# A change to a kernel

A Trainium2 kernel in raw Bass for eight cores. Each change is traced through the code before it is run; then its result is given, and at the end why.

## The inputs

From the reference program:

~~~python
D_MODEL = 1024
BATCH = 4
SEQ = 8192
DEPTH = 1
HEAD_DIM = 64
ATTN_HEADS = 8
KV_HEADS = 2
Q_PER_KV = ATTN_HEADS // KV_HEADS
WINDOW = 128
BLOCK = 128
ATTN_WIDTH = ATTN_HEADS * HEAD_DIM
KV_WIDTH = KV_HEADS * HEAD_DIM
POOL_WINDOWS = (2, 4, 8, 16)
POOL_GROUPS = len(POOL_WINDOWS)
POOL_WIDTH = D_MODEL - ATTN_WIDTH
POOL_GROUP_DIM = POOL_WIDTH // POOL_GROUPS
MIX_WIDTH = ATTN_WIDTH + POOL_WIDTH
IN_WIDTH = ATTN_WIDTH + 2 * KV_WIDTH + POOL_WIDTH
D_FF = ((8 * D_MODEL // 3 + 127) // 128) * 128
N_MOD = 9
ALPHA = (2.0 * DEPTH) ** 0.25
BETA = (8.0 * DEPTH) ** -0.25
LN_EPS = 1e-5
NEG_INF = -1e30
kernel_name = "hybrid_swa_sink_pool_macaron_deepnorm_adaln"
def setup_inputs(seed: int = 0) -> dict:
    key = jax.random.key(seed)
    ks = jax.random.split(key, 24)
    L, D, F = DEPTH, D_MODEL, D_FF
    nrm = lambda k, shape, s: jax.random.normal(k, shape, jnp.float32) * s
    col_scale = jnp.concatenate([
        jnp.ones((ATTN_WIDTH + KV_WIDTH,), jnp.float32),
        jnp.full((KV_WIDTH + POOL_WIDTH,), BETA, jnp.float32)])
    return {
        "x": nrm(ks[0], (BATCH, SEQ, D), 1.0),
        "c": nrm(ks[1], (BATCH, D), 1.0),
        "w_ada": nrm(ks[2], (L, D, N_MOD * D), 0.5 * D ** -0.5),
        "b_ada": nrm(ks[3], (L, N_MOD * D), 0.02),
        "ffn1_w_gate": nrm(ks[4], (L, D, F), D ** -0.5),
        "ffn1_w_up": nrm(ks[5], (L, D, F), BETA * D ** -0.5),
        "ffn1_w_down": nrm(ks[6], (L, F, D), BETA * F ** -0.5),
        "ln1_g": 1.0 + nrm(ks[7], (L, D), 0.02),
        "ln1_b": nrm(ks[8], (L, D), 0.02),
        "w_in": nrm(ks[9], (L, D, IN_WIDTH), D ** -0.5) * col_scale,
        "attn_sinks": nrm(ks[10], (L, ATTN_HEADS), 0.5),
        "pool_w_mix": nrm(ks[11], (L, POOL_GROUPS, POOL_GROUP_DIM, POOL_GROUP_DIM), POOL_GROUP_DIM ** -0.5),
        "pool_scale": 1.0 + nrm(ks[12], (L, POOL_WIDTH), 0.1),
        "w_out": nrm(ks[13], (L, MIX_WIDTH, D), BETA * MIX_WIDTH ** -0.5),
        "ln2_g": 1.0 + nrm(ks[14], (L, D), 0.02),
        "ln2_b": nrm(ks[15], (L, D), 0.02),
        "ffn2_w_gate": nrm(ks[16], (L, D, F), D ** -0.5),
        "ffn2_w_up": nrm(ks[17], (L, D, F), BETA * D ** -0.5),
        "ffn2_w_down": nrm(ks[18], (L, F, D), BETA * F ** -0.5),
        "ln3_g": 1.0 + nrm(ks[19], (L, D), 0.02),
        "ln3_b": nrm(ks[20], (L, D), 0.02),
    }
~~~

## The kernel

This version passes the check below. Parts that the changes do not touch are left out, as marked.

~~~python
import numpy as np
import ml_dtypes
from collections import deque
from contextlib import ExitStack
import concourse.bass as bass
import concourse.mybir as mybir
from concourse.bass_utils import run_bass_kernel_spmd
F32 = mybir.dt.float32
BF16 = mybir.dt.bfloat16
ALU = mybir.AluOpType
AF = mybir.ActivationFunctionType
D = 1024
FF = 2816
NFC = 22
SEQ = 8192
NOWN = 32
NBLK = 33
TOK_OWN = 4096
ALPHA = 2.0 ** 0.25
LN_EPS = 1e-5
EPS_POST = LN_EPS / (ALPHA * ALPHA)
POOL_WINDOWS = (2, 4, 8, 16)
ENG = ("pe", "act", "dve", "pool", "sp")
PG = 2048
NPAGE = 33
GSC = (0.5 / ALPHA, 1.0 / ALPHA, 0.5 / ALPHA)
class Buf:
    def __init__(self, name):
        self.name = name
        self.last_w = None
        self.readers = {}
        self.overlaps = []
def tie(a, b):
    a.overlaps.append(b)
    b.overlaps.append(a)
class Prog:
    def __init__(self, nc, es):
        self.nc = nc
        self.es = es
        self.sems = {e: es.enter_context(nc.semaphore("s_" + e)) for e in ENG}
        self.cnt = {e: 0 for e in ENG}
        self.dcnt = {}
        self.q = {e: [] for e in ENG}
        self.waited = {e: {} for e in ENG}
    def sem(self, name):
        self.sems[name] = self.es.enter_context(self.nc.semaphore(name))
        self.dcnt[name] = 0
        return name
    def op(self, eng, fn, reads=(), writes=(), dma=None, waits=()):
        need = {}
        def add(ev):
            if ev is not None and need.get(ev[0], 0) < ev[1]:
                need[ev[0]] = ev[1]
        for b in reads:
            add(b.last_w)
        for b in writes:
            for o in [b] + b.overlaps:
                add(o.last_w)
                for ev in o.readers.items():
                    add(ev)
        for ev in waits:
            add(ev)
        wl = []
        for k, v in need.items():
            if k == eng == "pe":
                continue
            if self.waited[eng].get(k, 0) >= v:
                continue
            self.waited[eng][k] = v
            wl.append((k, v))
        if dma is not None:
            self.dcnt[dma] += 16
            ev = (dma, self.dcnt[dma])
        else:
            self.cnt[eng] += 1
            ev = (eng, self.cnt[eng])
        self.q[eng].append((wl, fn, ev))
        for b in reads:
            if b.readers.get(ev[0], 0) < ev[1]:
                b.readers[ev[0]] = ev[1]
        for b in writes:
            b.last_w = ev
            b.readers = {}
        return ev
    def flush(self, block):
        qs, sems = self.q, self.sems
        def mk(eng):
            def body(e):
                for wl, fn, ev in qs[eng]:
                    for k, v in wl:
                        e.wait_ge(sems[k], v)
                    fn(e).then_inc(sems[ev[0]], 1 if ev[0] in ENG else 16)
            return body
# ... lines 94 to 98 left out
class Ring:
    def __init__(self, P, name, tiles):
        self.t = tiles
        self.B = [Buf(f"{name}{i}") for i in range(len(tiles))]
        self.ld = [P.sem(f"l_{name}{i}") for i in range(len(tiles))]
        self.st = [P.sem(f"t_{name}{i}") for i in range(len(tiles))]
        self.free = deque(range(len(tiles)))
class Banks:
    def __init__(self):
        self.busy = [False] * 8
        self.stamp = [0] * 8
        self.clock = 0
        self.B = [Buf(f"ps{i}") for i in range(8)]
# ... lines 112 to 125 left out
    def free(self, b, n):
        self.clock += 1
        for i in range(b, b + n):
            self.busy[i] = False
            self.stamp[i] = self.clock
def build_program():
    nc = bass.Bass("TRN2", target_bir_lowering=False)
    def din(name, shape, dt=F32):
        return nc.dram_tensor(name, list(shape), dt, kind="ExternalInput").ap()
    x_c = din("x_c", [NBLK, 128, D])
# ... lines 136 to 149 left out
    out_c = nc.dram_tensor("out_c", [NOWN, 128, D], F32, kind="ExternalOutput").ap()
    scr_x1 = nc.dram_tensor("scr_x1", [NBLK, 128, D], F32).ap()
    scr_x2 = nc.dram_tensor("scr_x2", [NOWN, 128, D], F32).ap()
    scr_n = [nc.dram_tensor(f"scr_n{i}", [NBLK, 128, D], BF16).ap() for i in range(3)]
    scr_g = [nc.dram_tensor(f"scr_g{i}", [1, D], F32).ap() for i in range(3)]
    with ExitStack() as es:
        P = Prog(nc, es)
        def sb(name, shape, dt=F32):
            return es.enter_context(nc.sbuf_tensor("t_" + name, list(shape), dt))
        W = sb("W", [128, NPAGE * PG], BF16)
# ... lines 160 to 162 left out
        xs_t = [sb(f"xs{i}", [128, D]) for i in range(5)]
# ... lines 164 to 175 left out
        ss = sb("ss", [128, 4, 4])
        stt = sb("stt", [128, 8, 2, 6])
        mhalf = sb("mhalf", [128, 1])
# ... lines 179 to 181 left out
        ps = es.enter_context(nc.psum_tensor("ps", [128, 8, 512], F32))
        aT = aTt[:].rearrange("p (f n) -> p f n", n=512)
        n_t = [nn[:, i * D:(i + 1) * D] for i in range(3)]
# ... lines 185 to 188 left out
        xs = Ring(P, "xs", xs_t)
        nr = Ring(P, "n", n_t)
        s_na = [P.sem(f"d_na{i}") for i in range(3)]
        s_nn = P.sem("d_nn")
# ... lines 193 to 199 left out
        B_ss = [Buf(f"ss{i}") for i in range(4)]
# ... lines 201 to 205 left out
        def bp(b, n=1):
            return bk.B[b:b + n]
        def pair(b):
            return ps[:, b:b + 2, :].rearrange("p a n -> p (a n)")
        B_x1 = [Buf(f"x1_{i}") for i in range(NBLK)]
        B_n = [[Buf(f"n{a}_{i}") for i in range(NBLK)] for a in range(3)]
        B_x2 = [Buf(f"x2_{i}") for i in range(NOWN)]
        B_none, B_ones = Buf("none"), Buf("ones")
        LNP = [(lng0, B_lng, s_lng, lnb0, B_lnb, s_lnb), (crow, B_crow, s_crow, gate, B_gate, s_gate),
               (lng0, B_lng, s_lng, lnb0, B_lnb, s_lnb)]
        AO = 5120
# ... lines 217 to 228 left out
        def region(name, lo, hi):
            b = Buf(name)
            for f in range(NFC):
                if f * 512 < hi and lo < (f + 1) * 512:
                    tie(b, B_aT[f])
            return b
        def inpage(name, *pages):
            b = Buf(name)
            for p in pages:
                tie(b, B_page[p])
            return b
# ... lines 240 to 261 left out
        H = [hT[:], aTt[:, 0:4096].rearrange("p (k n) -> p k n", n=512), n_t[2].rearrange("p (k n) -> p k n", n=128)]
        B_H = [[Buf(f"hT{i}") for i in range(8)], [region(f"hB{i}", i * 512, (i + 1) * 512) for i in range(8)], [nr.B[2]] * 8]
        s_H = [[P.sem(f"d_h{i}{q}") for q in range(2)] for i in range(3)]
        lanes = {"post": deque(), "pre": deque(), "w": deque()}
        def tick(n=1):
            for _ in range(n):
                for q in lanes.values():
                    while q:
                        try:
                            next(q[0])
                            break
                        except StopIteration:
                            q.popleft()
        def finish_lane(*names):
            while any(lanes[k] for k in names):
                tick()
        def take(ring):
            while not ring.free:
                tick()
            return ring.free.popleft()
        def gtake(ring):
            while not ring.free:
                yield
            return ring.free.popleft()
        ctr = {"sg": 0, "pre": 0, "post": 0}
        def nxt(k, n):
            v = ctr[k] % n
            ctr[k] += 1
            return v
        def stat_slot(lane):
            return nxt(lane, 4) + (4 if lane == "pre" else 0)
        def load(dst, src, buf, sem, eng="sp", reads=(), waits=()):
            return P.op(eng, lambda e: e.dma_start(out=dst, in_=src), reads=reads, writes=[buf], dma=sem, waits=waits)
        def load_ln(i, both=(0, 1)):
            g, Bg, sg_, b, Bb, sb_ = LNP[i]
            if 0 in both:
                load(g[:], lng_d[i].partition_broadcast(128), Bg, sg_)
            if 1 in both:
                load(b[:], lnb_d[i].partition_broadcast(128), Bb, sb_)
        def gu_page(f, fc):
            return fc if f == 0 else (11 + fc if fc < 8 else 14 + fc if fc < 19 else fc)
        def dn_page(f, fc):
            return 22 + fc // 2 if f == 0 else fc // 2
        def dn_off(f, fc):
            return (22 * PG if f == 0 else 0) + fc * D
        def cast_gu(f, fc, waits=()):
            p = gu_page(f, fc)
            P.op("pool", lambda e: e.dma_start(out=W[:, p * PG:(p + 1) * PG], in_=wgu_d[f][fc]), writes=[B_page[p]],
                 dma=s_page[p], waits=waits)
        def cast_dn(f, i):
            p = dn_page(f, 2 * i)
            P.op("pool", lambda e: e.dma_start(out=W[:, p * PG:(p + 1) * PG].rearrange("p (c n) -> p c n", n=D),
                                               in_=wdn_d[f][2 * i:2 * i + 2].rearrange("c p n -> p c n")),
                 writes=[B_page[p]], dma=s_page[p])
        def xs_load(src, B_src, waits=()):
            k = yield from gtake(xs)
            load(xs_t[k][:], src, xs.B[k], xs.ld[k], reads=[B_src], waits=waits)
            return k
        def dot(v, Bs, j):
            r, kk = divmod(j, 8)
            P.op("dve", lambda e: e.scalar_tensor_tensor(out=v, in0=v, scalar=1.0, in1=crow[:], op0=ALU.mult,
                                                         op1=ALU.mult, accum_out=msc[:, r, kk:kk + 1]),
                 reads=Bs + [B_crow], writes=Bs + [B_msc[r]])
            if kk == 7:
                mod_bias(r)
        def gate_out(i):
            r = 3 * i + 2
            P.op("dve", lambda e: e.tensor_scalar_mul(out=gsq[:, 0:8], in0=msc[:, r, :], scalar1=GSC[i]),
                 reads=[B_msc[r]], writes=[B_gsq])
            P.op("dve", lambda e: e.transpose(out=gsT[:], in_=gsq[:]), reads=[B_gsq], writes=[B_gsT])
            to = scr_g[i].rearrange("o (k q j) -> (o k) q j", q=4, j=32)
            for q in range(4):
                ev = P.op("sp", lambda e, q=q: e.dma_start(out=to[:, q, :], in_=gsT[32 * q:32 * q + 8, :]), reads=[B_gsT], dma=s_scg)
            B_scg[i].last_w = ev
        def mod_bias(r):
            if r % 3 == 2:
                P.op("dve", lambda e: e.tensor_tensor(out=msc[:, r, :], in0=msc[:, r, :], in1=bcol[:, r, :], op=ALU.add),
                     reads=[B_const, B_msc[r]], writes=[B_msc[r]])
                gate_out(r // 3)
            else:
                P.op("dve", lambda e: e.scalar_tensor_tensor(out=msc[:, r, :], in0=msc[:, r, :], scalar=float(r % 3),
                                                             in1=bcol[:, r, :], op0=ALU.add, op1=ALU.add),
                     reads=[B_const, B_msc[r]], writes=[B_msc[r]])
        def staged(items, use, ahead=2, rest=0, waits=()):
            pend = deque()
            for i, (src, B_src) in enumerate(items):
                k = yield from xs_load(src, B_src, waits if i == 0 else ())
                pend.append((k, i))
                yield
                if len(pend) > ahead:
                    k, j = pend.popleft()
                    use(k, j)
                    yield
                for _ in range(rest):
                    yield
            while pend:
                k, j = pend.popleft()
                use(k, j)
                yield
        def mods(lo, hi, ahead, rest=0):
            def use(k, i):
                dot(xs_t[k][:], [xs.B[k]], lo + i)
                xs.free.append(k)
            yield from staged([(adaT[j], B_none) for j in range(lo, hi)], use, ahead, rest)
        def load_gate(i, dst, buf, sem):
            load(dst, scr_g[i].partition_broadcast(128), buf, sem, reads=[B_scg[i]])
        def fold_out():
            kg = yield from gtake(xs)
            load_gate(1, xs_t[kg][:], xs.B[kg], xs.ld[kg])
            kw = yield from gtake(xs)
            load(xs_t[kw][:, 0:512], wmixT_d, xs.B[kw], xs.ld[kw])
            yield
            yield
            for g in range(4):
                P.op("dve", lambda e, g=g: e.tensor_scalar_mul(out=xs_t[kw][:, g * 128:(g + 1) * 128],
                                                               in0=xs_t[kw][:, g * 128:(g + 1) * 128], scalar1=small[:, 4 + g:5 + g]),
                     reads=[xs.B[kw], B_const], writes=[xs.B[kw]])
            yield
            def use(k, c):
                if c >= 4:
                    P.op("dve", lambda e: e.tensor_tensor(out=wo_v[:, c - 4, :], in0=xs_t[k][:], in1=xs_t[kg][:], op=ALU.mult),
                         reads=[xs.B[k], xs.B[kg]], writes=[B_page[5 + (c - 4) // 2]])
                else:
                    b = bk.get(2)
                    def mm(e):
                        for h in range(2):
                            ins = e.matmul(ps[:, b + h, :], lhsT=xs_t[kw][:, c * 128:(c + 1) * 128],
                                           rhs=xs_t[k][:, h * 512:(h + 1) * 512], start=True, stop=True)
                        return ins
                    P.op("pe", mm, reads=[xs.B[k], xs.B[kw]], writes=bp(b, 2))
                    P.op("dve", lambda e: e.tensor_tensor(out=wo_v[:, 4 + c, :], in0=pair(b), in1=xs_t[kg][:], op=ALU.mult),
                         reads=bp(b, 2) + [xs.B[kg]], writes=[B_page[7 + c // 2]])
                    bk.free(b, 2)
                    if c == 3:
                        xs.free.append(kw)
                if c == 7:
                    xs.free.append(kg)
                xs.free.append(k)
            yield from staged([(w_out_d[(c + 4) % 8], B_none) for c in range(8)], use, 1)
        def stats(src, B_src, s):
            for h in range(2):
                P.op("dve", lambda e, h=h: e.bn_stats(out=stt[:, s, h, :], in_=src[:, h * 512:(h + 1) * 512]), reads=[B_src], writes=[B_st[s]])
        def finish_stats(s, eps):
            P.op("dve", lambda e: e.bn_aggr(out=mv[:, s, :], in_=stt[:, s, :, :].rearrange("p a s -> p (a s)")), reads=[B_st[s]], writes=[B_st[s]])
            P.op("dve", lambda e: e.tensor_scalar_add(out=rs[:, s, 0:1], in0=mv[:, s, 1:2], scalar1=eps), reads=[B_st[s]], writes=[B_st[s]])
            P.op("pool", lambda e: e.tensor_tensor(out=rs[:, s, 1:2], in0=rs[:, s, 0:1], in1=mhalf[:], op=ALU.pow),
                 reads=[B_st[s], B_ones], writes=[B_rs[s]])
        def normalize(dst, B_dst, src, B_src, s):
            P.op("dve", lambda e: e.tensor_scalar(out=dst, in0=src, scalar1=mv[:, s, 0:1], scalar2=rs[:, s, 1:2], op0=ALU.subtract, op1=ALU.mult),
                 reads=[B_src, B_st[s], B_rs[s]], writes=[B_dst])
        def store(dst, B_dst, ring, k, eng="pool"):
            P.op(eng, lambda e: e.dma_start(out=dst, in_=ring.t[k] if ring is nr else ring.t[k][:]), reads=[ring.B[k]], writes=[B_dst],
                 dma=(ring.st if eng == "pool" else s_na)[k])
        def load_hT(a, blks, hb, rows=None):
            nb = len(blks)
            src = scr_n[a][blks[0]:blks[0] + nb].rearrange("b p d -> (b p) d")
            for q in range(2):
                P.op("sp", lambda e, q=q: e.dma_start_transpose(out=H[hb][:, 4 * q:4 * q + 4, 0:nb * 128], in_=src[:, q * 512:(q + 1) * 512]),
                     reads=[B_n[a][b] for b in blks], writes=B_H[hb][4 * q:4 * q + 4], dma=s_H[hb][q])
        def modulate(mi, hb, nb, engs):
            for kc in range(8):
                sc, sh = msc[:, 3 * mi + 1, kc:kc + 1], msc[:, 3 * mi, kc:kc + 1]
                v = H[hb][:, kc, 0:nb * 128]
                rd = [B_H[hb][kc], B_msc[3 * mi], B_msc[3 * mi + 1]]
                if engs[kc] == "d":
                    P.op("dve", lambda e, v=v, sc=sc, sh=sh: e.tensor_scalar(out=v, in0=v, scalar1=sc, scalar2=sh, op0=ALU.mult, op1=ALU.add),
                         reads=rd, writes=[B_H[hb][kc]])
                else:
                    P.op("act", lambda e, v=v, sc=sc, sh=sh: e.activation(out=v, in_=v, func=AF.Identity, scale=sc, bias=sh),
                         reads=rd, writes=[B_H[hb][kc]])
        def pre_gen(f, blks, done, waits=()):
            a = 2 * f
            pend, stq = deque(), deque()
            def use(k, i):
                s = stat_slot("pre")
                stats(xs_t[k], xs.B[k], s)
                finish_stats(s, LN_EPS)
                pend.append((k, s, blks[i]))
            def norm():
                k, s, blk = pend.popleft()
                kn = yield from gtake(nr)
                normalize(n_t[kn], nr.B[kn], xs_t[k][:], xs.B[k], s)
                xs.free.append(k)
                yield
                yield
                store(scr_n[a][blk], B_n[a][blk], nr, kn, "act")
                nr.free.append(kn)
                done.append(blk)
            src = [(x_c[b], B_none) if f == 0 else (scr_x2[b], B_x2[b]) for b in blks]
            for _ in staged(src, use, 1, waits=waits):
                yield
                if pend:
                    yield from norm()
            while pend:
                yield from norm()
        outs = []
        def post_gen(f, k, blk):
            r, B = xs_t[k], xs.B[k]
            lg, Bg, _, lb, Bb, _ = LNP[2 * f]
            s = stat_slot("post")
            stats(r, B, s)
            yield
            finish_stats(s, EPS_POST)
            P.op("dve", lambda e: e.scalar_tensor_tensor(out=r[:], in0=r[:], scalar=mv[:, s, 0:1], in1=lg[:], op0=ALU.subtract, op1=ALU.mult),
                 reads=[B, B_st[s], Bg], writes=[B])
            yield
            P.op("dve", lambda e: e.scalar_tensor_tensor(out=r[:], in0=r[:], scalar=rs[:, s, 1:2], in1=lb[:], op0=ALU.mult, op1=ALU.add),
                 reads=[B, B_rs[s], Bb], writes=[B])
            if f == 1:
                store(out_c[blk], B_none, xs, k)
                outs.append((xs.st[k], P.dcnt[xs.st[k]]))
                xs.free.append(k)
                return
            store(scr_x1[blk], B_x1[blk], xs, k)
            yield
            s2 = stat_slot("post")
            stats(r, B, s2)
            yield
            finish_stats(s2, LN_EPS)
            kn = yield from gtake(nr)
            yield
            normalize(n_t[kn], nr.B[kn], r[:], B, s2)
            store(scr_n[1][blk], B_n[1][blk], nr, kn)
            xs.free.append(k)
            nr.free.append(kn)
        def gateup(f, fc, T, split=False):
            b = bk.get(2)
            pg = gu_page(f, fc)
            def mm(e, kcs=range(8)):
                for kc in kcs:
                    for gu in range(2):
                        o = pg * PG + gu * 1024 + kc * 128
                        ins = e.matmul(ps[:, b + gu, 0:T], lhsT=W[:, o:o + 128], rhs=hT[:, kc, 0:T], start=(kc == 0), stop=(kc == 7))
                return ins
            def mg(e):
                for gu in range(2):
                    for kc in range(8):
                        o = pg * PG + gu * 1024 + kc * 128
                        ins = e.matmul(ps[:, b + gu, 0:T], lhsT=W[:, o:o + 128], rhs=hT[:, kc, 0:T], start=(kc == 0), stop=(kc == 7))
                return ins
            if split:
                for kc in range(8):
                    P.op("pe", lambda e, kc=kc: mm(e, [kc]), reads=[B_page[pg], B_H[0][kc]], writes=bp(b, 2))
            else:
                P.op("pe", mg, reads=[B_page[pg]] + B_H[0], writes=bp(b, 2))
            i = nxt("sg", 2)
            P.op("act", lambda e: e.activation(out=sgt[:, i, 0:T], in_=ps[:, b, 0:T], func=AF.Silu), reads=bp(b), writes=[B_sg[i]])
            P.op("dve", lambda e: e.tensor_tensor(out=aT[:, fc, 0:T], in0=ps[:, b + 1, 0:T], in1=sgt[:, i, 0:T], op=ALU.mult),
                 reads=bp(b + 1) + [B_sg[i]], writes=[B_aT[fc]])
            bk.free(b, 2)
        def down_mm(f, b, h, bank, lo, hi):
            def mm(e):
                for fc in range(lo, hi):
                    o = dn_off(f, fc) + h * 512
                    ins = e.matmul(ps[:, bank, :], lhsT=aT[:, fc, b * 128:(b + 1) * 128], rhs=W[:, o:o + 512],
                                   start=(fc == 0), stop=(fc == NFC - 1))
                return ins
            P.op("pe", mm, reads=B_aT[lo:hi] + [B_page[p] for p in sorted({dn_page(f, fc) for fc in range(lo, hi)})], writes=bp(bank))
        def fetch(f, b):
            src, B_src = (x_c, [B_none] * NBLK) if f == 0 else (scr_x2, B_x2)
            k = take(xs)
            load(xs_t[k][:], src[b], xs.B[k], xs.ld[k], reads=[B_src[b]])
            return k
        def gated(bank, h):
            P.op("dve", lambda e: e.tensor_tensor(out=ps[:, bank, :], in0=ps[:, bank, :], in1=gate[:, h * 512:(h + 1) * 512], op=ALU.mult),
                 reads=bp(bank) + [B_gate], writes=bp(bank))
        def residual(f, k, bank, blk):
            P.op("dve", lambda e: e.tensor_tensor(out=xs_t[k][:], in0=pair(bank), in1=xs_t[k][:], op=ALU.add),
                 reads=bp(bank, 2) + [xs.B[k]], writes=[xs.B[k]])
            bk.free(bank, 2)
            lanes["post"].append(post_gen(f, k, blk))
        def ffn(f, tiles, g_hook, d_hook, fc0=0):
            for t, blks in enumerate(tiles):
                nb = len(blks)
                last = t + 1 == len(tiles)
                first = f == 0 and t == 0
                ready = []
                for fc in range(fc0 if t == 0 else 0, NFC):
                    gateup(f, fc, nb * 128, first and fc == 0)
                    if fc == (10 if first else max(5, fc0)) and not last:
                        lanes["pre"].append(pre_gen(f, tiles[t + 1], ready, [(s_page[13], 16)] if first else ()))
                    g_hook(t, fc)
                    tick(2)
                if first:
                    finish_lane("pre")
                    load_hT(0, tiles[1], 0)
                    modulate(0, 0, 4, "aaaaaaaa")
                    bs = [bk.get(2) for _ in range(4)]
                    for i in range(NFC // 2):
                        for b in range(4):
                            for h in range(2):
                                down_mm(0, b, h, bs[b] + h, 2 * i, 2 * i + 2)
                    ys = []
                    for b in range(4):
                        k = take(xs)
                        P.op("act", lambda e, k=k, b=b: e.activation(out=xs_t[k][:], in_=pair(bs[b]), func=AF.Copy), reads=bp(bs[b], 2),
                             writes=[xs.B[k]])
                        bk.free(bs[b], 2)
                        ys.append(k)
                    lanes["w"].append(first_gate(ys, blks))
                    continue
                if not last:
                    while len(ready) < len(tiles[t + 1]):
                        tick()
                xk = [fetch(f, blks[0])]
                for b in range(nb):
                    bank = bk.get(2)
                    if b == 0:
                        down_mm(f, b, 0, bank, 0, 20)
                        down_mm(f, b, 0, bank, 20, NFC)
                    else:
                        down_mm(f, b, 0, bank, 0, NFC)
                    if b + 1 < nb:
                        xk.append(fetch(f, blks[b + 1]))
                    if b == 0 and not last:
                        load_hT(2 * f, tiles[t + 1], 0)
                        modulate(2 * f, 0, len(tiles[t + 1]), "aaaaaaaa")
                    gated(bank, 0)
                    tick()
                    if last:
                        d_hook(b, 0)
                    down_mm(f, b, 1, bank + 1, 0, NFC)
                    gated(bank + 1, 1)
                    if last and f == 0 and b == nb - 1:
                        load_ln(1, (1,))
                    residual(f, xk[b], bank, blks[b])
                    if last:
                        d_hook(b, 1)
                    tick(2)
        def proj_qk(hb, blks, c):
            T = len(blks) * 128
            b = bk.get(1)
            def mm(e):
                for kc in range(8):
                    ins = e.matmul(ps[:, b, 0:T], lhsT=win_v[:, kc, c * 128:(c + 1) * 128], rhs=H[hb][:, kc, 0:T], start=(kc == 0), stop=(kc == 7))
                return ins
            P.op("pe", mm, reads=B_page[0:5] + B_H[hb], writes=bp(b))
            if c < 4:
                qb = ((blks[0] - 1) // 4) % 2
                P.op("act", lambda e: e.activation(out=qT[qb][:, c, 0:T], in_=ps[:, b, 0:T], func=AF.Copy), reads=bp(b), writes=[B_qT[qb]])
            else:
                s = (blks[0] - 1) % 8
                P.op("act", lambda e: e.activation(out=kT[:, s:s + len(blks), :].rearrange("p s n -> p (s n)"), in_=ps[:, b, 0:T], func=AF.Copy),
                     reads=bp(b), writes=B_kT[s:s + len(blks)])
            bk.free(b, 1)
        def proj_v(hb, j, b):
            p0 = bk.get(2)
            def mm(e):
                for kc in range(8):
                    l = H[hb][:, kc, j * 128:(j + 1) * 128]
                    for h in range(2):
                        ins = e.matmul(ps[:, p0 + h, 0:320], lhsT=l, rhs=win_v[:, kc, 640 + h * 320:960 + h * 320], start=(kc == 0), stop=(kc == 7))
                return ins
            P.op("pe", mm, reads=B_page[0:5] + B_H[hb], writes=bp(p0, 2))
            sc = small[:, 8:9] if b == 0 else 1.0
            P.op("act", lambda e: e.activation(out=vp[:, b % 6, :].rearrange("p (a n) -> p a n", n=320), in_=ps[:, p0:p0 + 2, 0:320],
                                               func=AF.Copy if b else AF.Identity, scale=sc),
                 reads=bp(p0, 2) + [B_const], writes=[B_vp[b % 6]])
            bk.free(p0, 2)
        def e_slot(n):
            return n % 2 + (2 if n < 2 else 0)
        def scores(n):
            gb, iE = n + 1, e_slot(n)
            qb = (n // 4) % 2
            for jj in range(2):
                sl = (gb - 2 + jj) % 8
                b = bk.get(2)
                def mm(e, sl=sl, b=b):
                    for kv in range(2):
                        ins = e.matmul(ps[:, b + kv, :].rearrange("p (c q) -> p c q", c=4), lhsT=kT[kv * 64:(kv + 1) * 64, sl, :],
                                       rhs=qT[qb][kv * 64:(kv + 1) * 64, :, (n % 4) * 128:(n % 4 + 1) * 128], start=True, stop=True)
                    return ins
                P.op("pe", mm, reads=[B_kT[sl], B_qT[qb]], writes=bp(b, 2))
                P.op("act", lambda e, jj=jj, b=b: e.activation(out=E_v[iE][:, jj, :, :], in_=ps[:, b:b + 2, :], func=AF.Exp, scale=0.125),
                     reads=bp(b, 2), writes=[B_Ej[iE][jj]])
                bk.free(b, 2)
                mi = 0 if jj else (2 if n == 0 else 1)
                ev = E_v[iE][:, jj, :, :].rearrange("p k (c q) -> p (k c) q", q=128)
                P.op("dve", lambda e, ev=ev, mi=mi: e.tensor_tensor(out=ev, in0=ev, in1=masks[:, mi, :].unsqueeze(1).to_broadcast([128, 8, 128]),
                                                                    op=ALU.mult), reads=[B_Ej[iE][jj], B_am], writes=[B_Ej[iE][jj]])
        def attend(n, between=None):
            gb, iE, iA = n + 1, e_slot(n), n % 2
            sp_, sc_ = (gb - 1) % 6, gb % 6
            b = bk.get(2)
            def mm(e):
                for jj in range(2):
                    for kv in range(2):
                        ins = e.matmul(ps[kv * 64:(kv + 1) * 64, b + 1, :], lhsT=ones[:], rhs=E_v[iE][:, jj, kv, :],
                                       start=(jj == 0), stop=(jj == 1))
                return ins
            def mo(e):
                for jj, sl in ((0, sp_), (1, sc_)):
                    for kv in range(2):
                        ins = e.matmul(ps[kv * 64:(kv + 1) * 64, b, :], lhsT=vp[:, sl, kv * 64:(kv + 1) * 64], rhs=E_v[iE][:, jj, kv, :],
                                       start=(jj == 0), stop=(jj == 1))
                return ins
            P.op("pe", mm, reads=B_Ej[iE] + [B_ones], writes=bp(b + 1))
            P.op("pe", mo, reads=[B_vp[sp_], B_vp[sc_]] + B_Ej[iE], writes=bp(b))
            b2 = bk.get(1)
            a0 = 8 if n == 0 else 4
            def mmp(e):
                for g in range(4):
                    e.matmul(ps[:, b2, g * 128:(g + 1) * 128], lhsT=vp[:, sp_, 128 + g * 128:256 + g * 128], rhs=amat[:, g, :], start=True, stop=False)
                    ins = e.matmul(ps[:, b2, g * 128:(g + 1) * 128], lhsT=vp[:, sc_, 128 + g * 128:256 + g * 128], rhs=amat[:, a0 + g, :],
                                   start=False, stop=True)
                return ins
            P.op("pe", mmp, reads=[B_vp[sp_], B_vp[sc_], B_am], writes=bp(b2))
            P.op("dve", lambda e: e.tensor_tensor(out=den.rearrange("p (c q) -> p c q", c=4), in0=ps[:, b + 1, :].rearrange("p (c q) -> p c q", c=4),
                                                  in1=small[:, 0:4].unsqueeze(2).to_broadcast([128, 4, 128]), op=ALU.add),
                 reads=bp(b + 1) + [B_const], writes=[B_den])
            P.op("act", lambda e: e.activation(out=pool_v[iA].rearrange("p c q -> p (c q)"), in_=ps[:, b2, :], func=AF.Copy),
                 reads=bp(b2), writes=[B_pool[iA]])
            bk.free(b2, 1)
            P.op("act", lambda e: e.activation(out=den, in_=den, func=AF.Ln), reads=[B_den], writes=[B_den])
            P.op("act", lambda e: e.activation(out=den, in_=den, func=AF.Exp, scale=-1.0), reads=[B_den], writes=[B_den])
            if between:
                between()
            P.op("dve", lambda e: e.tensor_tensor(out=attn_v[iA].rearrange("p c q -> p (c q)"), in0=ps[:, b, :], in1=den, op=ALU.mult),
                 reads=bp(b) + [B_den], writes=[B_attn[iA]])
            bk.free(b, 2)
        def mix_stats(k):
            s = stat_slot("post")
            stats(xs_t[k], xs.B[k], s)
            finish_stats(s, EPS_POST)
            return s
        def mix_norm(k, s, n):
            r, B = xs_t[k], xs.B[k]
            lg, Bg, _, lb, Bb, _ = LNP[1]
            P.op("dve", lambda e: e.scalar_tensor_tensor(out=r[:], in0=r[:], scalar=mv[:, s, 0:1], in1=lg[:], op0=ALU.subtract, op1=ALU.mult),
                 reads=[B, B_st[s], Bg], writes=[B])
            P.op("act", lambda e: e.activation(out=r[:], in_=r[:], func=AF.Copy, scale=rs[:, s, 1:2]), reads=[B, B_rs[s]], writes=[B])
            P.op("pool", lambda e: e.tensor_tensor(out=r[:], in0=r[:], in1=lb[:], op=ALU.add), reads=[B, Bb], writes=[B])
            store(scr_x2[n], B_x2[n], xs, k)
            xs.free.append(k)
        def mix_out(n, k):
            iA = n % 2
            b = bk.get(2)
            def mm(e):
                for h in range(2):
                    for c in range(8):
                        l = attn_v[iA][:, c, :] if c < 4 else pool_v[iA][:, c - 4, :]
                        ins = e.matmul(ps[:, b + h, :], lhsT=l, rhs=wo_v[:, c, h * 512:(h + 1) * 512], start=(c == 0), stop=(c == 7))
                return ins
            P.op("pe", mm, reads=[B_attn[iA], B_pool[iA]] + B_page[5:9], writes=bp(b, 2))
            P.op("dve", lambda e: e.tensor_tensor(out=xs_t[k][:], in0=pair(b), in1=xs_t[k][:], op=ALU.add),
                 reads=bp(b, 2) + [xs.B[k]], writes=[xs.B[k]])
            bk.free(b, 2)
# ... lines 709 to 711 left out
        for i in range(4):
            load(x0_v[i], x_c[i], B_x0[i], s_x0[i])
        for dst, src in ((bcol[:].rearrange("p r k -> p (r k)"), bcol_d), (ident[:], ident_d), (small[:], small_d)):
            ev = P.op("act", lambda e, dst=dst, src=src: e.dma_start(out=dst, in_=src), dma=s_const)
        B_const.last_w = ev
        P.op("act", lambda e: e.activation(out=crow[:], in_=crow[:], func=AF.Silu), reads=[B_crow], writes=[B_crow])
        P.op("dve", lambda e: e.memset(ones[:], 1.0), writes=[B_ones])
        P.op("dve", lambda e: e.memset(mhalf[:], -0.5), writes=[B_ones])
        P.op("dve", lambda e: e.memset(gsq[:], 0.0), writes=[B_gsq])
        stage = [W[:, (17 + j) * PG:(18 + j) * PG].bitcast(F32) for j in range(16)]
        s_ada = [P.sem(f"d_ada{j}") for j in range(16)]
        ada_ev = []
        for j in range(16):
            ada_ev.append(load(stage[j], adaT[j], B_page[17 + j], s_ada[j]))
        kns0 = [(n_t[take(nr)], nr.B[i]) for i in range(3)] + [(n0_v, B_n0)]
        for i, (dst, B_dst) in enumerate(kns0):
            P.op("act", lambda e, i=i, dst=dst: e.activation(out=dst, in_=x0_v[i], func=AF.Identity, accum_out=ss[:, i, 0:1]),
                 reads=[B_x0[i]], writes=[B_dst, B_ss[i]])
            P.op("act", lambda e, i=i: e.activation(out=ss[:, i, 0:1], in_=ss[:, i, 0:1], func=AF.Copy, scale=-1.0 / D),
                 reads=[B_ss[i]], writes=[B_ss[i]])
            P.op("act", lambda e, i=i, dst=dst: e.activation(out=dst, in_=x0_v[i], func=AF.Square, bias=ss[:, i, 0:1], accum_out=ss[:, i, 1:2]),
                 reads=[B_x0[i], B_ss[i]], writes=[B_dst, B_ss[i]])
            P.op("pool", lambda e, i=i: e.tensor_scalar(out=ss[:, i, 1:2], in0=ss[:, i, 1:2], scalar1=1.0 / D, scalar2=LN_EPS, op0=ALU.mult,
                                                        op1=ALU.add), reads=[B_ss[i]], writes=[B_ss[i]])
            P.op("pool", lambda e, i=i: e.tensor_tensor(out=ss[:, i, 2:3], in0=ss[:, i, 1:2], in1=mhalf[:], op=ALU.pow),
                 reads=[B_ss[i], B_ones], writes=[B_ss[i]])
        for i, (dst, B_dst) in enumerate(kns0):
            P.op("act", lambda e, i=i: e.activation(out=ss[:, i, 3:4], in_=ss[:, i, 0:1], func=AF.Copy, scale=ss[:, i, 2:3]),
                 reads=[B_ss[i]], writes=[B_ss[i]])
            P.op("act", lambda e, i=i, dst=dst: e.activation(out=dst, in_=x0_v[i], func=AF.Identity, scale=ss[:, i, 2:3], bias=ss[:, i, 3:4]),
                 reads=[B_x0[i], B_ss[i]], writes=[B_dst])
        P.op("act", lambda e: e.activation(out=small[:, 0:4], in_=small[:, 0:4], func=AF.Exp), reads=[B_const], writes=[B_const])
        for j in range(16):
            dot(stage[j], [B_page[17 + j]], j)
        for fc in range(NFC):
            cast_gu(0, fc, waits=[ada_ev[12]] if fc == 0 else ())
        for i in range(NFC // 2):
            cast_dn(0, i)
        for q in range(2):
            b0 = bk.get(2)
            tv = ps[:, b0:b0 + 2, :].bitcast(BF16).rearrange("p a (b n) -> p (a b) n", n=512)
            def tr(e, q=q, tv=tv):
                for j in range(4):
                    kc = 4 * q + j
                    for b in range(4):
                        ins = e.transpose(out=tv[:, j, b * 128:(b + 1) * 128], in_=kns0[b][0][:, kc * 128:(kc + 1) * 128], identity=ident[:])
                return ins
            P.op("pe", tr, reads=[B for _, B in kns0] + [B_const], writes=bp(b0, 2))
            for j in range(4):
                kc = 4 * q + j
                sc, sh = msc[:, 1, kc:kc + 1], msc[:, 0, kc:kc + 1]
                rd = bp(b0, 2) + [B_msc[0], B_msc[1]]
                if j // 2:
                    P.op("dve", lambda e, j=j, kc=kc, sc=sc, sh=sh, tv=tv: e.tensor_scalar(out=hT[:, kc, :], in0=tv[:, j, :], scalar1=sc, scalar2=sh,
                                                                                         op0=ALU.mult, op1=ALU.add), reads=rd, writes=[B_H[0][kc]])
                else:
                    P.op("act", lambda e, j=j, kc=kc, sc=sc, sh=sh, tv=tv: e.activation(out=hT[:, kc, :], in_=tv[:, j, :], func=AF.Identity,
                                                                                      scale=sc, bias=sh), reads=rd, writes=[B_H[0][kc]])
            bk.free(b0, 2)
        nr.free.extend((0, 1, 2))
        def first_gate(ys, blks):
            spots = [(lng0[:], [B_lng], s_lng), (lnb0[:], [B_lnb], s_lnb), (gate[:], [B_gate], s_gate),
                     (nn[:, 0:2 * D].bitcast(F32), [nr.B[0], nr.B[1]], s_nn)]
            nr.free.remove(0)
            nr.free.remove(1)
            def ld(j):
                v, Bs, sm = spots[j % 4]
                P.op("sp", lambda e: e.dma_start(out=v, in_=adaT[16 + j]), writes=Bs, dma=sm, waits=[(s_page[30], 16)])
            for j in range(4):
                ld(j)
            for j in range(8):
                dot(spots[j % 4][0], spots[j % 4][1], 16 + j)
                if j < 4:
                    ld(j + 4)
                yield
            nr.free.extend((0, 1))
            load_gate(0, gate[:], B_gate, s_gate)
            load_ln(0)
            yield
            for b in range(4):
                k = yield from xs_load(x_c[blks[b]], B_none)
                yield
                y = ys[b]
                P.op("dve", lambda e, y=y: e.tensor_tensor(out=xs_t[y][:], in0=xs_t[y][:], in1=gate[:], op=ALU.mult),
                     reads=[xs.B[y], B_gate], writes=[xs.B[y]])
                yield
                P.op("dve", lambda e, y=y, k=k: e.tensor_tensor(out=xs_t[y][:], in0=xs_t[y][:], in1=xs_t[k][:], op=ALU.add),
                     reads=[xs.B[y], xs.B[k]], writes=[xs.B[y]])
                xs.free.append(k)
                lanes["post"].append(post_gen(0, y, blks[b]))
                yield
        own0 = [1, 2, 3, 4]
        def g_hook0(t, fc):
            if t == 1 and fc == 12:
                lanes["w"].append(mods(24, 72, 1, 3))
            if t == len(tiles0) - 1:
                if fc == 0:
                    finish_lane("w")
                    load_ln(1, (0,))
                if fc == 6:
                    P.op("pool", lambda e: e.dma_start(out=W[:, 0:5 * PG], in_=w_in_d), writes=B_page[0:5], dma=s_page[0])
                if fc == 9:
                    lanes["w"].append(fold_out())
                if fc == 14:
                    while 2 not in nr.free:
                        tick()
                    nr.free.remove(2)
                    load_hT(1, [0], 2)
                    modulate(1, 2, 1, "dddddddd")
                if fc == NFC - 1:
                    load(amat.rearrange("p s n -> p (s n)"), amat_d, B_am, s_am)
                    load(masks.rearrange("p s n -> p (s n)"), masks_d, B_am, s_am)
                    load_hT(1, own0, 0)
                    modulate(1, 0, 4, "aaaaaaaa")
        def d_hook0(b, h):
            if (b, h) == (0, 0):
                proj_qk(2, [0], 4)
                proj_v(2, 0, 0)
                nr.free.append(2)
                proj_qk(0, own0, 4)
            elif (b, h) == (0, 1):
                proj_qk(0, own0, 0)
                proj_qk(0, own0, 1)
            elif (b, h) == (1, 0):
                proj_qk(0, own0, 2)
                proj_qk(0, own0, 3)
            elif (b, h) == (1, 1):
                proj_v(0, 0, 1)
                proj_v(0, 1, 2)
                scores(0)
            elif (b, h) == (2, 0):
                scores(1)
        ffn(0, tiles0, g_hook0, d_hook0)
        xk = {}
        def fetch_x1(n):
            k = take(xs)
            load(xs_t[k][:], scr_x1[n + 1], xs.B[k], xs.ld[k], reads=[B_x1[n + 1]])
            xk[n] = k
        nxt_tile = [[4 * t + 1 + j for j in range(4)] for t in range(9)]
# ... lines 851 to 855 left out
        for i in (0, 1):
            while i not in nr.free:
                tick()
            nr.free.remove(i)
        fetch_x1(0)
        G = 0
        def more_g():
            nonlocal G
            gateup(1, G, 512)
            G += 1
        def proj(hb, nb, what):
            for kind, j in what:
                if kind == "v":
                    proj_v(hb, j, nb[j])
                else:
                    proj_qk(hb, nb, j)
        plan = [([("k", 4)], [("q", 0), ("q", 1)]), ([("q", 2), ("q", 3)], []), ([("v", 0)], [("v", 1)]), ([("v", 2)], [("v", 3)])]
        prev = None
        for n in range(NOWN):
# ... lines 875 to 878 left out
            if n < 17:
                cast_gu(1, n)
            elif n in (27, 28):
                cast_gu(1, n - 10)
            if n >= 28:
                cast_dn(1, n - 28)
            if n + 1 < NOWN:
                fetch_x1(n + 1)
            if prev is not None:
                s = mix_stats(prev[0])
            if n + 2 < NOWN:
# ... lines 890 to 892 left out
            if t == 7:
                more_g()
            post = (lambda p=prev, s=s: mix_norm(p[0], s, p[1])) if prev is not None else None
            if n + 1 < NOWN:
                attend(n + 1, post)
            elif post:
                post()
            if n:
# ... lines 901 to 905 left out
            if n == 0:
                proj(hb, nb, pa + pb)
            if t < 6 and i == 0:
                load_hT(1, nxt_tile[t + 2], t % 2)
            if t < 6 and i == 2:
                modulate(1, t % 2, 4, "adadadad")
            if 8 <= n < 24:
                j, ph = divmod(n - 8, 4)
                if ph == 0:
                    load(x2_v[j % 2], scr_x2[j], B_xv[j % 2], s_xv[j % 2], reads=[B_x2[j]])
                elif ph == 1:
                    sj = stat_slot("pre")
                    stats(x2_v[j % 2], B_xv[j % 2], sj)
                    finish_stats(sj, LN_EPS)
                elif ph == 3:
                    normalize(n_t[2], nr.B[2], x2_v[j % 2], B_xv[j % 2], sj)
                    store(scr_n[2][j], B_n[2][j], nr, 2)
            if n == 24:
                load_hT(2, [0, 1, 2, 3], 0)
            if n == 26:
                modulate(2, 0, 4, "adadadad")
            if n < 7:
                tick(3)
            elif n == 7:
                finish_lane("post")
                load_ln(2)
                nr.free.remove(2)
        nr.free.extend((0, 1, 2))
        s = mix_stats(prev[0])
        mix_norm(prev[0], s, prev[1])
        for fc in (19, 20, 21):
# ... lines 937 to 941 left out
        finish_lane("post")
        P.op("pool", lambda e: e.nop(), waits=outs)
        with nc.Block() as blk:
            P.flush(blk)
    return nc
_NC_CACHE = {}
def _consts():
# ... lines 949 to 952 left out
    gen = np.zeros((2, 4, 128, 128), np.float32)
    first = np.zeros((4, 128, 128), np.float32)
    for g, w in enumerate(POOL_WINDOWS):
        for t in range(128):
# ... lines 957 to 962 left out
            n = min(t + 1, w)
            for u in range(max(t - w + 1, 0), t + 1):
                first[g, u, t] += 1.0 / n
            first[g, t, t] -= 1.0
    return cur, prev, gen, first
def kernel(x, c, w_ada, b_ada, ffn1_w_gate, ffn1_w_up, ffn1_w_down, ln1_g, ln1_b,
           w_in, attn_sinks, pool_w_mix, pool_scale, w_out, ln2_g, ln2_b,
           ffn2_w_gate, ffn2_w_up, ffn2_w_down, ln3_g, ln3_b):
    f32 = lambda a: np.ascontiguousarray(np.asarray(a, dtype=np.float32))
    x, c = f32(x), f32(c)
    if "nc" not in _NC_CACHE:
        _NC_CACHE["nc"] = build_program()
    nc = _NC_CACHE["nc"]
    bf = ml_dtypes.bfloat16
    cur, prev, gen, first = _consts()
    def gu(wg, wu):
        a = np.stack([f32(wg[0]), f32(wu[0])]).reshape(2, 8, 128, NFC, 128)
        return np.ascontiguousarray(a.transpose(3, 2, 0, 1, 4)).reshape(NFC, 128, PG)
# ... lines 981 to 1004 left out
    for core in range(8):
# ... lines 1006 to 1011 left out
        sm = small.copy()
# ... lines 1013 to 1020 left out
    for core in range(8):
# ... lines 1022 to 1025 left out
~~~

## The check

Each version is built for the chip and then run in the instruction-level simulator with its race detector on. The run must end, and the outputs must be finite and agree with the reference within bounds. A version can fail by a data race, a semaphore race, a deadlock, NaN or inf, wrong values, a read of memory that it has not written, or a refusal by the build. The simulator fills memory that was never written with NaN and refuses most reads of bytes that still belong to an earlier tile.

## Change 1, to the kernel above

~~~diff
--- before.py
+++ after.py
@@ -454,6 +454,41 @@
                     yield from norm()
             while pend:
                 yield from norm()
+        def pre_act(blks, done):
+            pend = deque()
+            def use(k, i):
+                pend.append((k, i))
+            def norm():
+                k, i = pend.popleft()
+                kn = yield from gtake(nr)
+                x, Bx, d, Bd = xs_t[k][:], xs.B[k], n_t[kn], nr.B[kn]
+                P.op("act", lambda e: e.activation(out=d, in_=x, func=AF.Identity, accum_out=ss[:, i, 0:1]), reads=[Bx], writes=[Bd, B_ss[i]])
+                P.op("act", lambda e: e.activation(out=ss[:, i, 0:1], in_=ss[:, i, 0:1], func=AF.Copy, scale=-1.0 / D),
+                     reads=[B_ss[i]], writes=[B_ss[i]])
+                yield
+                P.op("act", lambda e: e.activation(out=d, in_=x, func=AF.Square, bias=ss[:, i, 0:1], accum_out=ss[:, i, 1:2]),
+                     reads=[Bx, B_ss[i]], writes=[Bd, B_ss[i]])
+                P.op("pool", lambda e: e.tensor_scalar(out=ss[:, i, 1:2], in0=ss[:, i, 1:2], scalar1=1.0 / D, scalar2=LN_EPS, op0=ALU.mult,
+                                                       op1=ALU.add), reads=[B_ss[i]], writes=[B_ss[i]])
+                P.op("pool", lambda e: e.tensor_tensor(out=ss[:, i, 2:3], in0=ss[:, i, 1:2], in1=mhalf[:], op=ALU.pow),
+                     reads=[B_ss[i], B_ones], writes=[B_ss[i]])
+                yield
+                yield
+                P.op("act", lambda e: e.activation(out=ss[:, i, 3:4], in_=ss[:, i, 0:1], func=AF.Copy, scale=ss[:, i, 2:3]),
+                     reads=[B_ss[i]], writes=[B_ss[i]])
+                P.op("act", lambda e: e.activation(out=d, in_=x, func=AF.Identity, scale=ss[:, i, 2:3], bias=ss[:, i, 3:4]),
+                     reads=[Bx, B_ss[i]], writes=[Bd])
+                xs.free.append(k)
+                yield
+                store(scr_n[0][blks[i]], B_n[0][blks[i]], nr, kn, "act")
+                nr.free.append(kn)
+                done.append(blks[i])
+            for _ in staged([(x_c[b], B_none) for b in blks], use, 1):
+                yield
+                if pend:
+                    yield from norm()
+            while pend:
+                yield from norm()
         outs = []
         def post_gen(f, k, blk):
             r, B = xs_t[k], xs.B[k]
@@ -538,7 +573,10 @@
                 ready = []
                 for fc in range(fc0 if t == 0 else 0, NFC):
                     gateup(f, fc, nb * 128, first and fc == 0)
-                    if fc == (10 if first else max(5, fc0)) and not last:
+                    if f == 0 and t == 1:
+                        if fc == 8:
+                            lanes["pre"].append(pre_act(tiles[t + 1], ready))
+                    elif fc == (10 if first else max(5, fc0)) and not last:
                         lanes["pre"].append(pre_gen(f, tiles[t + 1], ready, [(s_page[13], 16)] if first else ()))
                     g_hook(t, fc)
                     tick(2)
@@ -784,25 +822,34 @@
                 if j < 4:
                     ld(j + 4)
                 yield
-            nr.free.extend((0, 1))
             load_gate(0, gate[:], B_gate, s_gate)
             load_ln(0)
-            yield
+            v, Bs, sm = spots[3]
+            P.op("sp", lambda e, v=v: e.dma_start(out=v, in_=x_c[blks[0]]), writes=Bs, dma=sm)
+            nk = yield from xs_load(x_c[blks[1]], B_none)
+            for _ in range(5):
+                yield
             for b in range(4):
-                k = yield from xs_load(x_c[blks[b]], B_none)
-                yield
                 y = ys[b]
                 P.op("dve", lambda e, y=y: e.tensor_tensor(out=xs_t[y][:], in0=xs_t[y][:], in1=gate[:], op=ALU.mult),
                      reads=[xs.B[y], B_gate], writes=[xs.B[y]])
                 yield
-                P.op("dve", lambda e, y=y, k=k: e.tensor_tensor(out=xs_t[y][:], in0=xs_t[y][:], in1=xs_t[k][:], op=ALU.add),
-                     reads=[xs.B[y], xs.B[k]], writes=[xs.B[y]])
-                xs.free.append(k)
+                if b:
+                    v, Bs = xs_t[nk][:], [xs.B[nk]]
+                P.op("dve", lambda e, y=y, v=v: e.tensor_tensor(out=xs_t[y][:], in0=xs_t[y][:], in1=v, op=ALU.add),
+                     reads=[xs.B[y]] + Bs, writes=[xs.B[y]])
+                if b:
+                    xs.free.append(nk)
+                    if b < 3:
+                        nk = yield from xs_load(x_c[blks[b + 1]], B_none)
+                else:
+                    nr.free.extend((0, 1))
                 lanes["post"].append(post_gen(0, y, blks[b]))
-                yield
+                for _ in range(5 if b else 2):
+                    yield
         own0 = [1, 2, 3, 4]
         def g_hook0(t, fc):
-            if t == 1 and fc == 12:
+            if t == 2 and fc == 2:
                 lanes["w"].append(mods(24, 72, 1, 3))
             if t == len(tiles0) - 1:
                 if fc == 0:
~~~

### Trace

1. The diff, hunk by hunk.
 - Hunk 1 adds generator `pre_act(blks, done)`. It uses `xs` slots, `nr` slots, `ss[:, i, 0:4]`, `B_ss[i]`, and stores to `scr_n[0]` on semaphore `s_na[kn]`.
 - Hunk 2, in `ffn`: for `f == 0 and t == 1` it queues `pre_act(tiles[2], ready)` at fc 8, in place of `pre_gen` at fc 5.
 - Hunk 3, in `first_gate`: `nr` slots 0 and 1 are handed back later. The first x block goes to `spots[3]` on `s_nn`, the others go through one `xs` slot `nk`, and yields are added.
 - Hunk 3 also, in `g_hook0`: `mods(24, 72, 1, 3)` moves from t 1, fc 12 to t 2, fc 2.

2. Are the new `pre_act` operands legal? The accumulating `Identity`, `Copy` with scale `-1.0 / D`, `Square` with bias, the two pool ops, `Copy` with pointer scale and the final `Identity` have the same forms, shapes and engines as the startup loop over `kns0`. The Trainium skill's ScalarE page gives per-partition scale, bias and an accumulator output for ACTIVATE. Pool touches only SBUF here (`ss`, `mhalf`), so the PSUM ban does not apply.

3. Does a second use of `ss[:, i, 0:1]` as `accum_out` add to the old value? At startup nothing writes `ss` before its first `accum_out`, so adding to the destination would have brought in NaN. Column 1 is also accumulated after earlier ACT accumulations, with no reset. The output is therefore overwritten, and stale startup sums do no harm.

4. Arithmetic: column 0 holds the sum, then -mean. Column 1 holds sum((x-mean)^2), then var + eps. Column 2 is `pow` with -0.5, column 3 is -mean*rstd. The last op gives x*rstd - mean*rstd, as LayerNorm needs. The index `i` runs over one tile; `hT` is 512 columns wide, so at most four blocks, and `B_ss` has 4 entries. The `tiles0` definition is left out.

5. Are the cross-engine steps ordered? Each op names `B_ss[i]` in both reads and writes, and `op` skips a wait only for `k == eng == "pe"`. So ACT to ACT waits, Pool waits for `Square`, and ACT waits for `pow`. `d` is written three times under `Bd`; the store reads `nr.B[kn]` and waits for the last. `xs.free.append(k)` comes after the final read of `x` is recorded in `xs.B[k].readers`, so the next load into that slot waits for ACT.

6. Closures: each `norm()` call has its own frame, and `x, Bx, d, Bd, i` are set once there. The deferred lambdas therefore see fixed values at flush. `d` is `n_t[kn]`, already an access pattern. `ss` and `B_ss` exist before the generator.

7. `store(..., nr, kn, "act")` increments `s_na[kn]` by 16. Can two increments mix? A second store from slot kn follows a normalization that writes `nr.B[kn]`, and that waits for the first store as a reader. One DMA per semaphore is in flight on each slot, as the Trainium skill's DMA page asks.

8. Hunk 3, the `spots[3]` load. `ld(3)` brings `s_nn` to 16 and `ld(7)` to 32. The new DMA makes 48, with `writes=Bs`, Bs = `[nr.B[0], nr.B[1]]`. Their last writer is `dot` for j = 7, a DVE op that itself waited for 32. So the third DMA starts after DVE and no increments overlap. Size: `nn[:, 0:2 * D]` in bf16 is 4096 bytes per partition, which is 1024 fp32, the width of `x_c[blks[0]]`.

9. Does the b = 0 add wait for that load? It reads `[xs.B[y]] + Bs`, so it needs `s_nn` 48. `v=v` is bound per lambda. `nr.free.extend((0, 1))` follows the add, and both buffers carry the add as reader, so later users of slots 0 and 1 wait for it. `ld` has its own locals, so the new assignments to `v, Bs, sm` do not disturb it.

10. For b = 1, 2, 3, `v, Bs` become `xs_t[nk][:], [xs.B[nk]]`. `nk` was loaded with blks[1] before the loop. At b = 1 the slot is freed and blks[2] loaded; at b = 2 blks[3]; at b = 3 none. The pairing with `ys[b]` is right, and each reload waits for the preceding add through `xs.B[nk]`.

11. Can the build loop for ever over slots? `ys` holds 4 of 5 `xs` tiles. Two ticks come per fc, so the eight dots take fc 0 to 3, and step 9 (fc 4) takes the fifth tile. `pre_act` enters only at fc 8, after 16 ticks, so it cannot take that tile first.
 - Step 14 multiplies b = 0; step 15 adds, returns `nr` 0 and 1, and queues `post_gen`.
 - At steps 18 and 24 the slot is appended and taken within the same step, so `gtake` finds a free entry without yielding. `first_gate` always advances.
 - Each `post_gen` frees one `ys` tile and waits for no `xs` tile.

12. Could `pre_act` starve the post lane of `nr`? `norm` takes one `nr` slot and afterwards has only finite yields before returning it. It requests no `xs` tile while holding that slot. `post_gen` likewise holds one `nr` slot across one yield. Before step 15 slot 2 remains. `staged` with ahead 1 may hold one `xs` tile and wait for a second, but steps 18, 24 and 30 release the `ys` tiles through post. The loop on `ready` and the `take` in `fetch` keep ticking, so both end.

13. Device deadlock: every wait built by `op` names an event recorded earlier in emission, and the queues run in emission order. The new code passes no explicit waits. The dropped waits argument was already empty for t 1, because it applies only `if first`.

14. Is the gate ready for tile 1? `dot` 23 triggers `gate_out(0)`, then `load_gate` reads `B_scg[0]`, at about fc 4. `gated` in tile 1 is recorded after fc 21 and reads `B_gate`. The relative order of `load_ln(0)` before any `post_gen` is kept.

15. Hunk 3, the move of `mods`: are the late rows of `msc` finished before use? `finish_lane("w")` at fc 0 of the last tile drains `mods` before `load_ln(1, (0,))` overwrites `crow`, and before `fold_out` and `modulate(1, ...)`. With 33 blocks in tiles of at most four there are at least nine tiles, so t 2 is not the last.

16. Hunk 2 for other tiles: `f == 1, t == 1` falls to the `elif` as before, and for `f == 0` t 0 still starts at fc 10. `ready` receives every block of tiles[2], and `load_hT` waits on `B_n[0][b]`, set by `store`.

17. Weighing: no fault follows from the printed lines. The riskiest new access is the x block placed over `nr` slots 0 and 1; `writes=Bs` and `reads=[xs.B[y]] + Bs` close it, with the slots returned only afterwards. A build loop over slots was the other risk, closed by the same-step free and take of `nk`. The forecast is a pass.

Verdict before the run: it passes the check (chance of passing: 91 in 100).

### Result

The version passed the check. It also gave the right result on a Trainium2 chip.

## Why change 1 passed

A near version failed with a data race:

~~~text
RaceCondition: Single-core race (core 0)
WRITE(t_xs3) without proper synchronization with prior op WRITE(t_xs3) that updates d_nn to 48, but this WRITE only waited on d_nn >= 32. Both are SDMA packets (numbered per (queue, engine) ring, over the whole run, in the order their producers registered them): prior is packets on HWDGE queue of SP (qSPDynamicHW) engines 0,1,2,3,4,5,6,7,8,9,10,11,12,13,14,15 (#42 on engine 0); current is packets on HWDGE queue of SP (qSPDynamicHW) engines 0,1,2,3,4,5,6,7,8,9,10,11,12,13,14,15 (#43 on engine 0): same ring (engine 0), but no packet from #42 up to (not including) #43 carries DMB or WB, and a bit [cut]
[cut]
~~~

From that version to this one:

~~~diff
--- before.py
+++ after.py
@@ -826,5 +826,5 @@
             load_ln(0)
             v, Bs, sm = spots[3]
-            P.op("sp", lambda e: e.dma_start(out=v, in_=x_c[blks[0]]), writes=Bs, dma=sm)
+            P.op("sp", lambda e, v=v: e.dma_start(out=v, in_=x_c[blks[0]]), writes=Bs, dma=sm)
             nk = yield from xs_load(x_c[blks[1]], B_none)
             for _ in range(5):
~~~

The place most easily broken is the load of the first x block over `spots[3]`. `P.op` only queues its lambda; `flush` calls `fn(e)` later, after the generator has gone on to `v, Bs = xs_t[nk][:], [xs.B[nk]]` for b = 1, 2, 3. In this version `lambda e, v=v:` fixes the destination at `nn[:, 0:2 * D].bitcast(F32)`, so the DMA writes the bytes that `writes=Bs` declares and the b = 0 add reads.

The near version lacks only `v=v`. Its lambda read the final `v`, an `xs` tile, while its waits and its event still belonged to `nr.B[0]` and `nr.B[1]`. The message shows that: a WRITE to `t_xs3` that updates `d_nn` to 48, the third use of `s_nn` after 16 and 32. A later WRITE to the same tile waited only for 32, because no record on `xs.B[3]` named the 48.

The deciding rule comes from the code: a Python closure reads a rebound local when called, and the tracker orders only declared buffers. That two DMAs through one queue are not ordered by it is stated by the Trainium skill's DMA page, and the message agrees.

The trace in hindsight. Step 9 decided it: "`v=v` is bound per lambda", with step 8's 48 on `s_nn`, which the message repeats. It gives the binding only one short sentence and does not say what the late rebinding would do. Step 17 names the same access but credits `writes=Bs`, which the near version also has; `v=v` is what differs. Steps 11 and 12, on slot starvation, are settled for this build by the pass. Step 3 infers from the passing startup code that `accum_out` overwrites; the pass, on the chip as well, agrees. Step 4 notes that the `tiles0` definition is left out; step 15 assumes tiles of at most four blocks. Step 5 is false in a detail: it says that each op names `B_ss[i]` in both reads and writes, but in `pre_act` the first `Identity` names it only in `writes` and the last `Identity` only in `reads`. Its claim about skipped waits also leaves out that `op` drops a wait which the engine has already made. The ordering that it concludes still holds, because a reader waits for the last writer and a writer waits for the last writer and the readers.

To carry over. When a deferred lambda uses a local that the same generator later rebinds, check that the value is bound as a default argument; otherwise the instruction touches other bytes than the buffers declared in `reads` and `writes`.
